# A change to a kernel

A Trainium2 kernel in Tile. Each change is traced through the code before it is run; then its result is given, and at the end why.

## The inputs

From the reference program:

~~~python
D_MODEL = 1024
BATCH = 1
SEQ = 1024
DEPTH = 2
A_HEADS = 4
A_KEY_DIM = 128
A_VAL_DIM = 128
A_KEY_WIDTH = A_HEADS * A_KEY_DIM
A_WIDTH = A_HEADS * A_VAL_DIM
HGRN_CHUNK = 64
B_WIDTH = D_MODEL - A_WIDTH
B_BLOCKS = 8
B_BLOCK_DIM = B_WIDTH // B_BLOCKS
B_CONV = 4
RG_C = 8.0
C_HEADS = 16
C_HEAD_DIM = D_MODEL // C_HEADS
Q_BLOCK = 128
D_FF = 2816
FFN_CONV = 3
EPS = 1e-6
N_EVEN = (DEPTH + 1) // 2
N_ODD = DEPTH // 2
EVEN_SIZES = (A_KEY_WIDTH, A_KEY_WIDTH, A_WIDTH, A_WIDTH, B_WIDTH, B_WIDTH)
EVEN_IN = sum(EVEN_SIZES)
ODD_SIZES = (D_MODEL, D_MODEL, D_MODEL, C_HEADS)
ODD_IN = sum(ODD_SIZES)
kernel_name = 'hybrid_hgrn2_rglru_fox_convffn'
_drawn_inputs = setup_inputs
def setup_inputs(seed: int = 0) -> dict:
    key = jax.random.key(seed)
    ks = jax.random.split(key, 20)
    f32 = jnp.float32
    nrm = jax.random.normal
    a0 = jax.random.uniform(ks[11], (N_EVEN, B_WIDTH), f32, 0.9 ** (1.0 / RG_C), 0.999 ** (1.0 / RG_C))
    return {
        'x': nrm(ks[0], (BATCH, SEQ, D_MODEL), f32),
        'norm_gains': 1.0 + 0.1 * nrm(ks[1], (DEPTH, 4, D_MODEL), f32),
        'even_w_in': nrm(ks[2], (N_EVEN, D_MODEL, EVEN_IN), f32) * D_MODEL ** -0.5,
        'hgrn_lb_logits': 0.1 * nrm(ks[3], (DEPTH + 1, A_KEY_WIDTH), f32),
        'hgrn_norm': 1.0 + 0.1 * nrm(ks[4], (N_EVEN, A_WIDTH), f32),
        'rg_conv_w': nrm(ks[5], (N_EVEN, B_CONV, B_WIDTH), f32) * B_CONV ** -0.5,
        'rg_conv_b': 0.01 * nrm(ks[6], (N_EVEN, B_WIDTH), f32),
        'rg_wa': nrm(ks[7], (N_EVEN, B_BLOCKS, B_BLOCK_DIM, B_BLOCK_DIM), f32) * B_BLOCK_DIM ** -0.5,
        'rg_ba': 0.01 * nrm(ks[8], (N_EVEN, B_WIDTH), f32),
        'rg_wx': nrm(ks[9], (N_EVEN, B_BLOCKS, B_BLOCK_DIM, B_BLOCK_DIM), f32) * B_BLOCK_DIM ** -0.5,
        'rg_bx': 0.01 * nrm(ks[10], (N_EVEN, B_WIDTH), f32),
        'rg_lambda': jnp.log(a0) - jnp.log1p(-a0),
        'even_w_out': nrm(ks[12], (N_EVEN, A_WIDTH + B_WIDTH, D_MODEL), f32) * (A_WIDTH + B_WIDTH) ** -0.5,
        'odd_w_in': nrm(ks[13], (N_ODD, D_MODEL, ODD_IN), f32) * D_MODEL ** -0.5,
        'fox_f_bias': jax.random.uniform(ks[14], (N_ODD, C_HEADS), f32, 1.0, 5.0),
        'odd_w_out': nrm(ks[15], (N_ODD, D_MODEL, D_MODEL), f32) * D_MODEL ** -0.5,
        'ffn_w_up': nrm(ks[16], (DEPTH, D_MODEL, 2 * D_FF), f32) * D_MODEL ** -0.5,
        'ffn_conv_w': nrm(ks[17], (DEPTH, FFN_CONV, 2 * D_FF), f32) * FFN_CONV ** -0.5,
        'ffn_conv_b': 0.01 * nrm(ks[18], (DEPTH, 2 * D_FF), f32),
        'ffn_w_down': nrm(ks[19], (DEPTH, D_FF, D_MODEL), f32) * D_FF ** -0.5,
    }
def setup_inputs(seed=0):
    import zlib
    import numpy as np
    out = dict(_drawn_inputs(seed))
    spreads = {}
    factors = {'hgrn_lb_logits': 8.0, 'rg_ba': 34.946, 'rg_bx': 25.755, 'ffn_conv_b': 4.76}
    for name, (base, spread) in spreads.items():
        noise = np.random.default_rng([zlib.crc32(name.encode()), seed]).standard_normal(out[name].shape)
        drawn = base * np.exp(spread * noise) if base else spread * noise
        out[name] = __import__('jax').numpy.asarray(drawn.astype(out[name].dtype))
    for name, factor in factors.items():
        out[name] = (out[name] * factor).astype(out[name].dtype)
    return out
~~~

## The kernel

This version passes the check below. Parts that the changes do not touch are left out, as marked.

~~~python
from contextlib import ExitStack
import concourse.bass as bass
import concourse.tile as tile
from concourse import mybir
from concourse.masks import make_identity
from concourse._compat import with_exitstack
F32 = mybir.dt.float32
F32R = mybir.dt.float32r
I32 = mybir.dt.int32
BF16 = mybir.dt.bfloat16
U8 = mybir.dt.uint8
AF = mybir.ActivationFunctionType
# ... lines 13 to 16 left out
P = 128
D = 1024
T = 1024
KT = D // P
HT = 512
NH = T // HT
DFF = 2816
FT = DFF // P
EPS = 1e-6
NEG = -3.0e38
# ... lines 27 to 32 stand in the diff
def hybrid_kernel(
# ... lines 34 to 58 stand in the diff
    act, dve, pe, pool = nc.scalar, nc.vector, nc.tensor, nc.gpsimd
    const = ctx.enter_context(tc.tile_pool(name="const", bufs=1))
    dram = ctx.enter_context(tc.tile_pool(name="dram", bufs=1, space=DRAM))
    hpool = ctx.enter_context(tc.tile_pool(name="hpool", bufs=4))
# ... lines 63 to 65 left out
    wp = ctx.enter_context(tc.tile_pool(name="wp", bufs=4))
    small = ctx.enter_context(tc.tile_pool(name="small", bufs=3))
    psp = ctx.enter_context(tc.tile_pool(name="psp", bufs=2, space=PSUM))
    low = [False]
    def slot(name, shape=(P, D), dt=F32):
        return spool.tile(list(shape), dt, tag="s4", name=name)
    def half_slot(name, shape=(P, HT), dt=F32):
        return mpool.tile(list(shape), dt, tag="s2", name=name)
    def bank(name):
        return psp.tile([P, HT], F32, tag="b4", name=name, bufs=4)
    def pj():
        return psp.tile([P, HT], F32, tag="pj", name="pj")
    def tr():
        return psp.tile([P, 4, P], F32, tag="tr", name="tr")
    def scoped(name, bufs, space=None):
        kw = {} if space is None else {"space": space}
        return tc.tile_pool(name=name, bufs=bufs, reuse_waits="tile", **kw)
    x_rows = [x[0, t * P : (t + 1) * P, :] for t in range(8)]
    out_rows = [out[0, t * P : (t + 1) * P, :] for t in range(8)]
    mids = [
# ... lines 86 to 88 left out
    ident = const.tile([P, P], F32, name="ident")
    make_identity(nc, ident)
    def rsqrt(v, n, tagp):
        y = small.tile([P, n], F32, tag=f"ry{n}", name=f"ry_{tagp}")
        c = small.tile([P, n], F32, tag=f"rc{n}", name=f"rc_{tagp}")
        dve.tensor_scalar(
            out=y.bitcast(I32), in0=v.bitcast(I32), scalar1=-0.5, scalar2=float(0x5F3759DF),
            op0=ALU.mult, op1=ALU.add,
        )
        for _ in range(3):
            dve.tensor_tensor(out=c, in0=y, in1=y, op=ALU.mult)
            dve.scalar_tensor_tensor(out=c, in0=c, scalar=-0.5, in1=v, op0=ALU.mult, op1=ALU.mult)
            dve.scalar_tensor_tensor(out=y, in0=c, scalar=1.5, in1=y, op0=ALU.add, op1=ALU.mult)
        return y
# ... lines 103 to 111 left out
    def load_split(src, a, alloc=None):
        b = HT // a
        raw = rawp.tile([P, a, b], F32, tag="raw", name="raw")
        nc.sync.dma_start(out=raw, in_=src)
        if alloc is None:
            hl = wp.tile([P, 2, a, b], F32R, tag="hl", name="hl")
        else:
            hl = alloc([P, 2, a, b])
        act.copy(hl[:, 0], raw)
        (pool if low[0] else dve).tensor_tensor(out=hl[:, 1], in0=raw, in1=hl[:, 0].bitcast(F32), op=ALU.subtract)
        return hl
    def split(hi, lo, src):
        act.copy(hi, src)
        dve.tensor_tensor(out=lo, in0=src, in1=hi.bitcast(F32), op=ALU.subtract)
    def mm3(o, wh, wl, xh, xl, start, stop):
# ... lines 127 to 135 stand in the diff
            w = wt[k // 4]
            mm3(o, w[:, 0, k % 4], w[:, 1, k % 4], hh[:, k, :], hl[:, k, :], k == 0, k == KT - 1)
            yield
    def proj_cols(o, wt, h, half):
        for _ in proj_steps(o, wt, h, half):
            pass
    def new_h():
        return [
            tuple(hpool.tile([P, KT, HT], F32R, tag="hT", name=f"h{s}{i}") for s in "hl")
            for i in range(NH)
        ]
    def gain_bcast(l, i):
# ... lines 148 to 154 stand in the diff
        ss = small.tile([P, n], F32, tag=f"m{n}", name="ss")
        srcs = parts if isinstance(parts, list) else [parts]
        if len(srcs) == 2:
            dve.tensor_tensor(out=ss, in0=srcs[0], in1=srcs[1], op=ALU.add)
            dve.tensor_scalar(out=ss, in0=ss, scalar1=1.0 / D, scalar2=EPS, op0=ALU.mult, op1=ALU.add)
# ... lines 160 to 173 stand in the diff
                cs = slice(q * HT, (q + 1) * HT)
                dve.scalar_tensor_tensor(
                    out=hts[i][:, cs], in0=xts[i][:, cs], scalar=rs[:, i : i + 1], in1=g[q],
                    op0=ALU.mult, op1=ALU.mult,
                )
        return hts
    def turn_rows(ts, hts, h):
        for t, ht in zip(ts, hts):
            hh, hl = h[t // 4]
            c0 = (t % 4) * P
            for q in range(2):
                tp = tr()
                for k in range(4):
                    pe.transpose(tp[:, k, :], ht[:, (4 * q + k) * P : (4 * q + k + 1) * P], ident)
                split(hh[:, 4 * q : 4 * q + 4, c0 : c0 + P], hl[:, 4 * q : 4 * q + 4, c0 : c0 + P], tp)
    def pre_norm(ts, xts, g, h):
        turn_rows(ts, norm_rows(xts, g), h)
    def tok_proj(half, tiles, wsrc, xsrc, gpost, dst, tail, early, passes=((0, 1, 2, 3),), beside=None, part=None, kept={}):
# ... lines 192 to 204 left out
        acc = {tt: bank("dn") for tt in range(4)}
# ... lines 206 to 218 left out
        def gains(tts):
            for tt in tts:
                dve.tensor_tensor(out=y1[tt][:, HT:], in0=acc[tt], in1=gpost[1], op=ALU.mult)
        for ps in passes:
            if part:
                acc = dict(enumerate([pj(), pj()] + [tr().rearrange("p a b -> p (a b)") for _ in range(2)]))
                product(1, acc, [nk - 1])
            else:
                acc = {tt: bank("dn") for tt in ps}
# ... lines 228 to 231 left out
            for n in range(0, len(ps), 2):
                tts = ps[n : n + 2]
                xts = []
# ... lines 235 to 237 left out
                rs = moments(len(tts), [ss0[:, cols], ss1[:, cols]])
                if not early:
                    gains(tts)
                for i, tt in enumerate(tts):
                    xt = slot("xt")
# ... lines 243 to 254 left out
                tail([4 * half + tt for tt in tts], xts)
    def tail_to(hn, g):
        return lambda ts, xts: pre_norm(ts, xts, g, hn)
    def ffn(l, h, xsrc, dst, tail):
        gpost = gain_bcast(l, 3)
        cw = cws[l]
        for half in range(NH):
            acts = []
            for f in range(FT):
                low[0] = f < 4
# ... lines 265 to 271 stand in the diff
                    act.activation(
                        out=y, in_=u, func=AF.Identity, scale=cw[:, 2, c : c + 1], bias=cw[:, 3, c : c + 1]
                    )
                    for d in (1, 2):
                        wcol = cw[:, 2 - d, c : c + 1]
                        dve.scalar_tensor_tensor(
                            out=y[:, d:], in0=u[:, : HT - d], scalar=wcol, in1=y[:, d:],
                            op0=ALU.mult, op1=ALU.add,
                        )
                        if half:
                            dve.scalar_tensor_tensor(
                                out=y[:, :d], in0=halo[:, c, 2 - d :], scalar=wcol, in1=y[:, :d],
                                op0=ALU.mult, op1=ALU.add,
# ... lines 285 to 287 left out
                    conv.append(y)
                gt, vl = conv
                act.activation(out=gt, in_=gt, func=AF.Gelu_apprx_tanh)
                dve.tensor_tensor(out=gt, in0=gt, in1=vl, op=ALU.mult)
# ... lines 292 to 298 stand in the diff
            room = [hpool.tile([P, 4, 2, 1, HT], F32R, tag="hT", name="wk") for _ in range(4)]
            kept = {}
            def keep(k):
                if k < 16:
                    kept[k] = load_split(wsrc(k, 1), 1, lambda shape: room[k // 4][:, k % 4])
            tok_proj(half, acts, wsrc, xsrc, gpost, dst, tail, False, passes=PASSES, beside=keep, kept=kept)
# ... lines 305 to 321 stand in the diff
    later = []
    def after(n, fn):
        later.append([n, fn])
    def run_later(force=False):
        for it in later:
            it[0] -= 1
        while later:
            due = [it for it in later if force or it[0] <= 0]
            if not due:
                break
            for it in due:
# ... lines 333 to 356 stand in the diff
        dve.tensor_tensor(out=mx, in0=mx, in1=lbv[:, 2], op=ALU.max)
        ex = small.tile([P, 3, 4], F32, tag="ex", name="ex", bufs=1)
        for i in range(3):
            dve.tensor_tensor(out=ex[:, i], in0=lbv[:, i], in1=mx, op=ALU.subtract)
        act.activation(out=ex, in_=ex, func=AF.Exp)
        dve.tensor_tensor(out=mx, in0=ex[:, 0], in1=ex[:, 1], op=ALU.add)
        dve.tensor_tensor(out=mx, in0=mx, in1=ex[:, 2], op=ALU.add)
        dve.reciprocal(out=mx, in_=mx)
        dve.tensor_tensor(out=mx, in0=ex[:, 0], in1=mx, op=ALU.mult)
        for i, (a, b) in enumerate(((0.5, 0.5), (-0.5, 0.5), (0.5, -0.5))):
            dve.tensor_scalar(out=fgc[:, i], in0=mx, scalar1=a, scalar2=b, op0=ALU.mult, op1=ALU.add)
        for dst, src in ((hg, vec[:, 12:16]), (rba, vec[:, 36:40]), (rbx, vec[:, 40:44])):
            dve.tensor_scalar(out=dst, in0=src, scalar1=0.5, scalar2=None, op0=ALU.mult)
    def decay_vectors():
        lam = vec[:, 44:48]
        e = small.tile([P, 4], F32, tag="se", name="se", bufs=1)
        a1 = small.tile([P, 4], F32, tag="sa", name="sa", bufs=1)
        a2 = small.tile([P, 4], F32, tag="sb", name="sb", bufs=1)
        dve.scalar_tensor_tensor(out=e, in0=lam, scalar=-1.0, in1=lam, op0=ALU.mult, op1=ALU.min)
        act.activation(out=e, in_=e, func=AF.Exp)
        log1p_into(sph, e, a1, a2)
        dve.tensor_scalar(out=a1, in0=lam, scalar1=-1.0, scalar2=0.0, op0=ALU.mult, op1=ALU.max)
# ... lines 379 to 409 stand in the diff
        pool.affine_select(
            out=mtmp, in_=mtmp, pattern=[[64, 2], [1, 64]], compare_op=ALU.is_ge, fill=0.0,
            base=0, channel_multiplier=-1,
        )
        pool.affine_select(
            out=mtmp, in_=mtmp, pattern=[[-64, 2], [0, 64]], compare_op=ALU.is_ge, fill=0.0,
            base=0, channel_multiplier=1,
        )
        for i in range(4):
            dve.tensor_copy(mask[:, i, :], mtmp.rearrange("p a b -> p (a b)"))
        for z in scz:
            pool.memset(z, 0.0)
    def hgrn_blocks(hd):
        tiles = {}
        c0, c1, n1 = (fgc[:, i, hd : hd + 1] for i in range(3))
        prev = [None]
        def both(nm):
            if nm not in tiles:
# ... lines 428 to 434 stand in the diff
                decays(slice(0, 2))
        def decays(hs_):
            fg, k1, kh, b = (both(nm)[:, hs_].rearrange("p h c -> p (h c)") for nm in ("fg", "k1", "kh", "b"))
            n = hs_.stop - hs_.start
            dve.tensor_scalar(out=kh, in0=fg, scalar1=n1, scalar2=c1, op0=ALU.mult, op1=ALU.add)
            dve.tensor_scalar(out=fg, in0=fg, scalar1=c1, scalar2=c0, op0=ALU.mult, op1=ALU.add)
            act.activation(out=fg, in_=fg, func=AF.Ln)
            for i in range(n):
                cs = slice(i * HT, (i + 1) * HT)
                dve.tensor_tensor_scan(b[:, cs], rst, fg[:, cs], 0.0, ALU.mult, ALU.add)
            act.activation(out=fg, in_=b, func=AF.Exp)
            act.activation(out=k1, in_=b, func=AF.Exp, scale=-1.0)
            dve.tensor_tensor(out=k1, in0=k1, in1=kh, op=ALU.mult)
            b3 = b.rearrange("p (n c) -> p n c", c=64)
            dve.tensor_tensor(out=b3, in0=b3[:, :, 63:64].to_broadcast([P, 8 * n, 64]), in1=b3, op=ALU.subtract)
            act.activation(out=b, in_=b, func=AF.Exp)
            dve.tensor_tensor(out=kh, in0=kh, in1=b, op=ALU.mult)
            def turn(half):
                kT = tr()
                for i in range(4):
                    pe.transpose(kT[:, i, :], both("kh")[:, half, i * P : (i + 1) * P], ident)
                act.copy(both("kt")[:, half], kT.rearrange("p a b -> p (a b)"))
# ... lines 457 to 469 stand in the diff
                    pe.transpose(t[:, i, :], vT[:, i * P : (i + 1) * P], ident)
# ... lines 471 to 477 stand in the diff
            kt, v = (t.rearrange("p (a b) -> p a b", b=P) for t in (kt, v))
            st = tr()
            for i in range(4):
                cs = slice(i * P, (i + 1) * P)
                pe.matmul(st[:, i, :], k1[:, cs], q[:, cs], start=True, stop=True)
            sc = scz[half]
            dve.copy_predicated(sc, mask, st)
            ups = [bank("u").rearrange("p (a b) -> p a b", b=P) for _ in range(2)]
            for n in range(8):
                r0 = 64 * (n % 2)
                pe.matmul(
                    ups[n % 2][:, n // 2, :], kt[r0 : r0 + 64, n // 2, :], v[r0 : r0 + 64, n // 2, :],
                    start=True, stop=True,
                )
            states = []
            for n in range(8):
                states.append(prev[0])
                if n % 4 == 0:
                    sg4 = half_slot("S", (P, 4, P))
                s = sg4[:, n % 4, :]
                u = ups[n % 2][:, n // 2, :]
                if prev[0] is None:
                    dve.tensor_copy(s, u)
                else:
                    dve.scalar_tensor_tensor(
                        out=s, in0=prev[0], scalar=fg[:, 64 * n + 63 : 64 * n + 64], in1=u,
                        op0=ALU.mult, op1=ALU.add,
                    )
                prev[0] = s
            after(8, lambda: combine(half, states))
        def combine(half, states):
            q, sg, sc = both("q")[:, half], both("sg")[:, half], scz[half]
            v = both("v")[:, half].rearrange("p (a b) -> p a b", b=P)
            om = bank("om").rearrange("p (a b) -> p a b", b=P)
            for i in range(4):
                pe.matmul(om[:, i, :], sc[:, i, :], v[:, i, :], start=True, stop=False, skip_group_check=True)
                for e2 in range(2):
# ... lines 515 to 517 left out
                    c0 = i * P + 64 * e2
# ... lines 519 to 524 left out
            ss = small.tile([P, 4], F32, tag="ss4", name="ss4")
            dve.tensor_reduce(out=ss, in_=on, axis=AX.X, op=ALU.add)
            dve.tensor_scalar(out=ss, in0=ss, scalar1=1.0 / P, scalar2=EPS, op0=ALU.mult, op1=ALU.add)
            rs = rsqrt(ss, 4, "hg")
            dve.tensor_tensor(out=on, in0=om, in1=rs.unsqueeze(2).to_broadcast([P, 4, P]), op=ALU.mult)
            def finish():
                oT = tr()
                for i in range(4):
                    pe.transpose(oT[:, i, :], on[:, i, :], ident)
                dve.scalar_tensor_tensor(
                    out=sg, in0=sg, scalar=1.0, in1=oT.rearrange("p a b -> p (a b)"), op0=ALU.add, op1=ALU.mult
                )
                m = mix[hd][half] = slot("mix", (P, 2, HT), F32R)
                g_c = hg[:, hd : hd + 1]
                act.mul(m[:, 0], sg, g_c)
                dve.scalar_tensor_tensor(
# ... lines 541 to 556 stand in the diff
                dve.scalar_tensor_tensor(
                    out=xf[:, d:], in0=o[:, : HT - d], scalar=wcol, in1=xf[:, d:], op0=ALU.mult, op1=ALU.add
                )
                if half:
                    dve.scalar_tensor_tensor(
                        out=xf[:, :d], in0=rh[:, c, 3 - d :], scalar=wcol, in1=xf[:, :d],
                        op0=ALU.mult, op1=ALU.add,
                    )
            if not half:
# ... lines 566 to 572 stand in the diff
            if not half:
                return
            ra, ix, a, w = (t.rearrange("p h c -> p (h c)") for t in (gas, gxs, xfs, ws))
            dve.scalar_tensor_tensor(out=ix, in0=ix, scalar=1.0, in1=a, op0=ALU.add, op1=ALU.mult)
            act.activation(out=a, in_=ra, func=AF.Exp, scale=spn[:, cc], bias=spn[:, cc])
            act.activation(out=ra, in_=ra, func=AF.Tanh, scale=sph[:, cc], bias=sph[:, cc])
            dve.tensor_tensor(out=w, in0=a, in1=a, op=ALU.mult)
            dve.scalar_tensor_tensor(out=w, in0=w, scalar=1.0, in1=ra, op0=ALU.add, op1=ALU.mult)
            act.activation(out=w, in_=w, func=AF.Sqrt)
# ... lines 582 to 637 stand in the diff
    tail = tail_to(h2, gain_bcast(0, 2))
# ... lines 639 to 649 stand in the diff
    zd = dram.tile([16, T], F32, tag="zd", name="zd")
    gs = {}
    def gate_setup():
# ... lines 653 to 666 stand in the diff
            base=0, channel_multiplier=-1,
        )
        pool.affine_select(
# ... lines 670 to 672 left out
        onr = gs["crs"][:, 4, :]
        pool.tensor_copy(onr, ones)
# ... lines 675 to 677 left out
    def gate_logits(half):
        wf = gs["wf"]
        o = pj()
        hh, hl = h3[half]
        for k in range(KT):
            pe.matmul(o, wf[:, k, :], hh[:, k, :], start=(k == 0), stop=False)
            pe.matmul(o, wf[:, k, :], hl[:, k, :], start=False, stop=(k == KT - 1))
        zt = half_slot("zt", (16, HT))
        act.copy(zt, o[32:48, :])
# ... lines 687 to 693 stand in the diff
        log1p_into(ls, e, s1, s2)
        dve.tensor_scalar(out=z, in0=z, scalar1=0.0, scalar2=None, op0=ALU.min)
        dve.scalar_tensor_tensor(out=ls, in0=ls, scalar=-2.0, in1=z, op0=ALU.mult, op1=ALU.add)
        dve.tensor_tensor_scan(s1, ones, ls, 0.0, ALU.mult, ALU.add)
    def gate_rows():
        s1, pfx, c, crs = gs["seg"][2], gs["seg"][6], gs["seg"][7], gs["crs"]
        off = pj()
        pe.matmul(off[:, 0:2], pfx, s1[:, P - 2 : P], start=True, stop=True)
        offs = small.tile([P, 1], F32, tag="offs", name="offs", bufs=1)
# ... lines 703 to 719 left out
        if (par, nm) not in bufs:
# ... lines 721 to 737 left out
    def evac_k(j, half, o):
        cs = slice(half * HT, (half + 1) * HT)
        k1, k2 = proj[j]["k"]
# ... lines 741 to 747 left out
    def evac_v(j, half, o):
        vT = half_slot("vT")
        act.copy(vT, o)
        vs = proj[j]["v"]
        def finish():
            t = tr() if j == 7 else pj().rearrange("p (a b) -> p a b", b=P)
            for i in range(4):
                pe.transpose(t[:, i, :], vT[:, i * P : (i + 1) * P], ident)
            kb = slice(4 * half, 4 * half + 4)
            for i in range(2):
                mine, oth = MINE[i], MINE[1 - i]
                split(vs[i][:, kb, mine], vs[i][:, kb, oth], t[:, :, mine])
            if half:
# ... lines 761 to 767 stand in the diff
        def fetch(nm):
# ... lines 769 to 775 stand in the diff
                fetch(nm)
        for nm, half in order:
            if nm not in ws:
                fetch(nm)
            o = bank("pr") if j == 0 and nm == "q" else pj()
            for _ in proj_steps(o, ws[nm], h3, half):
                run_later()
                yield
            EVAC[nm](j, half, o)
            if nm == "k" and half:
# ... lines 786 to 789 left out
        for nm, src in (("q", qa), ("k", ka)):
# ... lines 791 to 795 left out
    def attention():
        groups = [(j, i, g4) for j in range(8) for i, g4 in (GORD if j < 7 else GLAST)]
        units, pieces = [], []
        for gi, (j, i, g4) in enumerate(groups):
            first = len(units)
# ... lines 801 to 812 left out
        outs = {}
        pend = []
        def score(gi, b, c0):
            j, i, g4 = groups[gi]
            q1, q2 = (proj[j]["q"][n][i] for n in range(2))
            k1, k2 = (proj[j]["k"][n][i] for n in range(2))
            nk = (b + 1) * P
            qs = slice(b * P, nk)
            st = prs[gi].setdefault(b, {"lgs": []})
            if c0 == 0:
                st["nm"] = small.tile([P, 2], F32, tag="nm", name="nm", bufs=6)
                st["sm"] = small.tile([P, 2], F32, tag="sm", name="sm", bufs=6)
                st["p"] = slot("pl") if b >= 4 else half_slot("ps")
            nm, sm, p = st["nm"], st["sm"], st["p"]
# ... lines 827 to 866 left out
        def weigh_unit(gi, u, pt, n):
# ... lines 868 to 886 left out
            if last:
# ... lines 888 to 890 left out
                c0 = 256 * (g4 % 2)
                nc.sync.dma_start(out=od[j][g4 // 2][mine, c0 : c0 + 256], in_=ot[mine, :])
        at = 0
        for n in range(len(units) + 1):
            while at < len(pieces) and pieces[at][0] <= n:
                _, gi, b, c0 = pieces[at]
# ... lines 897 to 899 left out
            if n < len(units):
                yield groups[units[n][0]][0], "t", n
                pend.append(turn_unit(*units[n]))
            if len(pend) == 2 or n == len(units):
                yield groups[pend[0][0]][0], "w", n
                weigh_unit(*pend.pop(0))
    ms = [[None] * 8 for _ in range(NH)]
    part = []
    EARLY = 2
    def load_mix(half, j):
        m = ms[half][j] = slot("m1", (P, 2, HT), F32R)
        oj = rawp.tile([P, HT], F32, tag="raw", name="oj")
# ... lines 912 to 919 stand in the diff
        def fetch():
# ... lines 921 to 927 stand in the diff
            if k == 0:
                acc = [pj() for _ in range(2)]
            if len(ready) < len(turns):
                fetch()
            w, m = ready[n], ms[0][k]
            for i in range(2):
                ah, al = (m[:, e, (t0 + i) * P : (t0 + i + 1) * P] for e in range(2))
                mm3(acc[i], ah, al, w[:, 0, 0], w[:, 1, 0], k == 0, k == 6)
                yield
# ... lines 937 to 944 left out
        for _ in early_out():
# ... lines 946 to 950 left out
        for _ in range(n):
# ... lines 952 to 955 left out
    first = project(0, [(nm, half) for half in range(NH) for nm in "qkv"])
# ... lines 957 to 959 left out
    def tail_attention(ts, xts):
        hts = norm_rows(xts, g3)
# ... lines 962 to 974 left out
    for _ in first:
# ... lines 976 to 1001 left out
    low[0] = False
    h4 = new_h()
    gpost = gain_bcast(1, 1)
    tail = tail_to(h4, gain_bcast(1, 2))
# ... lines 1006 to 1022 stand in the diff
    import concourse.tile as _tile
    from concourse import mybir as _mybir
# ... lines 1025 to 1032 stand in the diff
        dt = _mybir.dt.from_np(_np.dtype(dtype))
        args.append(nc.dram_tensor(f"out_{i}_dram", shape, dt, kind="ExternalOutput").ap())
    with _tile.TileContext(nc) as tc:
        hybrid_kernel(tc, *args)
# ... lines 1037 to 1039 left out
~~~

## The check

Each version is built for the chip and then run in the instruction-level simulator with its race detector on. The run must end, and the outputs must be finite and agree with the reference within bounds. A version can fail by a data race, a semaphore race, a deadlock, NaN or inf, wrong values, a read of memory that it has not written, or a refusal by the build. The simulator fills memory that was never written with NaN and refuses most reads of bytes that still belong to an earlier tile. Tile gives a tile its slot at its first write; tiles of one tag take their slots in the order in which the code first writes them, while other ready work may be reordered; a deadlock over slots is found when the kernel is built. The race detector takes semaphore waits and drains, with what follows from them, as order. Queue order serves between TensorE's matmuls and transposes, except in the row-tile case below; on another engine it does not order a compute instruction's write after an earlier compute instruction's read, whatever the distance. It also counts as data races, when nothing orders them, two engines on one PSUM bank and 32-partition quadrant, reads included; two matmuls from different row tiles of one tiling mode into one bank and quadrant; and two Pool instructions in which different Q7 cores both read or both write the same 16 partitions, the cores being counted from each operand's start partition. A wait on an engine's compute instruction covers its earlier compute instructions. Most reads of SBUF or PSUM bytes last written under another tensor's name are refused, padding included.

## Change 1, to the kernel above

~~~diff
--- before.py
+++ after.py
@@ -27,6 +27,7 @@
 NSLOT = 23
 NHALF = 11
 KDEL, SDEL, GDEL, YDEL = 26, 8, 14, 20
+SPREAD = 3
 ALT = ("query",)
 PASSES = ((0, 1), (2,), (3,))
 @with_exitstack
@@ -34,25 +35,21 @@
     ctx: ExitStack,
     tc: tile.TileContext,
     x: bass.AP,
-    norm_gains: bass.AP,
-    even_w_in: bass.AP,
-    hgrn_lb_logits: bass.AP,
-    hgrn_norm: bass.AP,
-    rg_conv_w: bass.AP,
-    rg_conv_b: bass.AP,
-    rg_wa: bass.AP,
-    rg_ba: bass.AP,
-    rg_wx: bass.AP,
-    rg_bx: bass.AP,
-    rg_lambda: bass.AP,
-    even_w_out: bass.AP,
-    odd_w_in: bass.AP,
-    fox_f_bias: bass.AP,
-    odd_w_out: bass.AP,
-    ffn_w_up: bass.AP,
-    ffn_conv_w: bass.AP,
-    ffn_conv_b: bass.AP,
-    ffn_w_down: bass.AP,
+    x_cols: bass.AP,
+    gains: bass.AP,
+    gain_cols: bass.AP,
+    vecs: bass.AP,
+    conv: bass.AP,
+    fox_bias: bass.AP,
+    w_first: bass.AP,
+    w_mix: bass.AP,
+    w_gates: bass.AP,
+    w_out0: bass.AP,
+    w_qkv: bass.AP,
+    w_forget: bass.AP,
+    w_out1: bass.AP,
+    w_up: bass.AP,
+    w_down: bass.AP,
     out: bass.AP,
 ):
     nc = tc.nc
@@ -127,9 +124,8 @@
         pe.matmul(o, wh, xh, start=start, stop=False)
         pe.matmul(o, wh, xl, start=False, stop=False)
         pe.matmul(o, wl, xh, start=False, stop=stop)
-    def load_cols(w, c0, alloc=None):
-        wr = w[:, c0 : c0 + P].rearrange("(k p) c -> p k c", p=P)
-        return [load_split(wr[:, 4 * i : 4 * i + 4, :], 4, alloc) for i in range(2)]
+    def load_cols(w, alloc=None):
+        return [load_split(w[i].rearrange("p (k c) -> p k c", k=4), 4, alloc) for i in range(2)]
     def proj_steps(o, wt, h, half):
         hh, hl = h[half]
         for k in range(KT):
@@ -148,7 +144,7 @@
         gs = []
         for n in range(2):
             g = half_slot(f"gain{l}{i}")
-            nc.gpsimd.dma_start(out=g, in_=norm_gains[l, i, n * HT : (n + 1) * HT].partition_broadcast(P))
+            nc.gpsimd.dma_start(out=g, in_=gains[l, i, n * HT : (n + 1) * HT].partition_broadcast(P))
             gs.append(g)
         return gs
     def moments(n, parts):
@@ -160,14 +156,14 @@
         else:
             dve.tensor_scalar(out=ss, in0=srcs[0], scalar1=1.0 / D, scalar2=EPS, op0=ALU.mult, op1=ALU.add)
         return rsqrt(ss, n, "m")
-    def norm_rows(xts, g, inplace=False):
+    def norm_rows(xts, g):
         n = len(xts)
         ss = small.tile([P, n], F32, tag=f"ss{n}", name="ss")
         hts = []
         for i in range(n):
-            ht = half_slot("sq", (P, D), BF16) if inplace else slot("ht")
+            ht = slot("ht")
             act.activation(out=ht, in_=xts[i], func=AF.Square, accum_out=ss[:, i : i + 1])
-            hts.append(xts[i] if inplace else ht)
+            hts.append(ht)
         rs = moments(n, ss)
         for i in range(n):
             for q in range(2):
@@ -265,7 +261,7 @@
                 conv = []
                 for s in range(2):
                     c = s * FT + f
-                    wt = load_cols(ffn_w_up[l], c * P)
+                    wt = load_cols(w_up[l, c])
                     u = pj()
                     proj_cols(u, wt, h, half)
                     y = half_slot("cv")
@@ -292,7 +288,7 @@
                 a = slot("act", (P, 2, HT), F32R)
                 split(a[:, 0], a[:, 1], gt)
                 acts.append(a)
-            wsrc = lambda k, nh: ffn_w_down[l, k * P : (k + 1) * P, nh * HT : (nh + 1) * HT].unsqueeze(1)
+            wsrc = lambda k, nh: w_down[l, k * P : (k + 1) * P, nh * HT : (nh + 1) * HT].unsqueeze(1)
             if l == 0 or half == 0:
                 tok_proj(half, acts, wsrc, xsrc, gpost, dst, tail, True)
                 continue
@@ -305,17 +301,17 @@
     fgc = const.tile([P, 3, 4], F32, name="fgc")
     hvec = const.tile([P, 16], F32, name="hvec")
     vec = const.tile([P, 48], F32, name="vec")
+    gcol = const.tile([P, KT], F32, name="gcol")
     sph = const.tile([P, 4], F32, name="sph")
     spn = const.tile([P, 4], F32, name="spn")
     cws = [const.tile([P, 4, 2 * FT], F32, name=f"cw{l}") for l in range(2)]
+    ones = const.tile([P, P], F32, name="ones")
     fb = const.tile([16, 1], F32, name="fb")
     halo = const.tile([P, 2 * FT, 2], F32, name="halo")
     rh = const.tile([P, 4, 3], F32, name="rh")
     mask = const.tile([P, 4, P], U8, name="mask")
-    rst = const.tile([P, HT], BF16, name="rst")
     cmask = const.tile([P, P], U8, name="cmask")
     negs = const.tile([P, P], F32, name="negs")
-    bdw = [const.tile([P, P], F32, name=f"bd{n}") for n in range(2)]
     hg, rba, rbx = (hvec[:, 4 * i : 4 * i + 4] for i in range(3))
     cvw = vec[:, 16:32].rearrange("p (r h) -> p r h", r=4)
     cvb = vec[:, 32:36]
@@ -333,24 +329,6 @@
                 later.remove(it)
                 it[1]()
     def mixer_vectors():
-        vt = half_slot("vt", (P, P))
-        pool.memset(vt, 0.0)
-        srcs = [
-            (hgrn_lb_logits.rearrange("r (h p) -> (r h) p", p=P), 12),
-            (hgrn_norm.rearrange("r (h p) -> (r h) p", p=P), 4),
-            (rg_conv_w[0].rearrange("r (h p) -> (r h) p", p=P), 16),
-            (rg_conv_b.rearrange("r (h p) -> (r h) p", p=P), 4),
-            (rg_ba.rearrange("r (h p) -> (r h) p", p=P), 4),
-            (rg_bx.rearrange("r (h p) -> (r h) p", p=P), 4),
-            (rg_lambda.rearrange("r (h p) -> (r h) p", p=P), 4),
-        ]
-        r = 0
-        for s, n in srcs:
-            nc.sync.dma_start(out=vt[r : r + n, :], in_=s)
-            r += n
-        tv = tr()[:, 0, :]
-        pe.transpose(tv, vt, ident)
-        dve.tensor_copy(vec, tv[:, :48])
         lbv = vec[:, 0:12].rearrange("p (r h) -> p r h", r=3)
         mx = small.tile([P, 4], F32, tag="mx", name="mx", bufs=1)
         dve.tensor_tensor(out=mx, in0=lbv[:, 0], in1=lbv[:, 1], op=ALU.max)
@@ -379,31 +357,9 @@
         dve.scalar_tensor_tensor(out=sph, in0=sph, scalar=2.0, in1=a1, op0=ALU.mult, op1=ALU.add)
         dve.tensor_scalar(out=sph, in0=sph, scalar1=4.0, scalar2=None, op0=ALU.mult)
         dve.tensor_scalar(out=spn, in0=sph, scalar1=-1.0, scalar2=None, op0=ALU.mult)
-    def conv_vectors():
-        for l in range(2):
-            for j in range(2):
-                ct = half_slot("ct", (P, P))
-                pool.memset(ct, 0.0)
-                for i in range(2):
-                    tap = 2 * j + i
-                    s = ffn_conv_w[l, tap] if tap < 3 else ffn_conv_b[l]
-                    nc.gpsimd.dma_start(
-                        out=ct[i * 2 * FT : (i + 1) * 2 * FT, :], in_=s.rearrange("(f p) -> f p", p=P)
-                    )
-                def turn(l=l, j=j, ct=ct):
-                    tv = tr()[:, 0, :]
-                    pe.transpose(tv, ct, ident)
-                    dve.tensor_copy(
-                        cws[l][:, 2 * j : 2 * j + 2, :], tv[:, : 4 * FT].rearrange("p (i f) -> p i f", i=2)
-                    )
-                after(16 + 4 * l + 2 * j, turn)
-        nc.gpsimd.dma_start(out=fb, in_=fox_f_bias.rearrange("o c -> c o"))
-    w_in = even_w_in[0]
     mix = [[None] * NH for _ in range(8)]
     h = new_h()
     scz = [half_slot("scz", (P, 4, P)) for _ in range(NH)]
-    for w in bdw:
-        pool.memset(w, 0.0)
     def masks():
         mtmp = half_slot("mtmp", (P, 2, 64))
         pool.memset(mtmp, 1.0)
@@ -428,7 +384,9 @@
                 tiles[nm] = slot(nm, (P, NH, HT))
             return tiles[nm]
         def forget(half, o):
-            act.activation(out=both("fg")[:, half], in_=o, func=AF.Tanh, scale=0.5)
+            fg = both("fg")[:, half]
+            scaled(fg, o, half)
+            act.activation(out=fg, in_=fg, func=AF.Tanh, scale=0.5)
             if hd == 0:
                 decays(slice(half, half + 1))
             elif half:
@@ -457,13 +415,14 @@
             for i in range(n):
                 after(KDEL + 2 * i, lambda half=hs_.start + i: turn(half))
         def query(half, o):
-            q = both("q")[:, half]
-            act.activation(out=q, in_=o, func=AF.Tanh, scale=0.5)
-            dve.scalar_tensor_tensor(out=q, in0=q, scalar=1.0, in1=o, op0=ALU.add, op1=ALU.mult)
+            q, y = both("q")[:, half], half_slot("s")
+            scaled(y, o, half)
+            act.activation(out=q, in_=y, func=AF.Tanh, scale=0.5)
+            dve.scalar_tensor_tensor(out=q, in0=q, scalar=1.0, in1=y, op0=ALU.add, op1=ALU.mult)
             dve.scalar_tensor_tensor(out=q, in0=q, scalar=0.5, in1=both("fg")[:, half], op0=ALU.mult, op1=ALU.mult)
         def value(half, o):
             vT = half_slot("s")
-            act.copy(vT, o)
+            scaled(vT, o, half)
             def turn():
                 t = tr()
                 for i in range(4):
@@ -471,7 +430,9 @@
                 act.copy(both("v")[:, half], t.rearrange("p a b -> p (a b)"))
             after(4, turn)
         def gate(half, o):
-            act.activation(out=both("sg")[:, half], in_=o, func=AF.Tanh, scale=0.5)
+            sg = both("sg")[:, half]
+            scaled(sg, o, half)
+            act.activation(out=sg, in_=sg, func=AF.Tanh, scale=0.5)
             after(SDEL, lambda: scores(half))
         def scores(half):
             fg, k1, q, kt, v = (both(nm)[:, half] for nm in ("fg", "k1", "q", "kt", "v"))
@@ -541,16 +502,17 @@
                     out=m[:, 1], in0=sg, scalar=g_c, in1=m[:, 0].bitcast(F32), op0=ALU.mult, op1=ALU.subtract
                 )
             after(10, finish)
-        return [(512, forget), (0, query), (1024, value), (1536, gate)]
+        return [(4 + hd, forget), (hd, query), (8 + hd, value), (12 + hd, gate)]
     hs = {}
     def rg_x(c):
         cc = slice(c, c + 1)
-        for w, src in zip(bdw, (rg_wa, rg_wx)):
-            for i in range(2):
-                nc.gpsimd.dma_start(out=w[64 * i : 64 * i + 64, 64 * i : 64 * i + 64], in_=src[0, 2 * c + i])
+        bdw = const.tile([P, 2, P], F32, tag="bdw", name="bdw")
+        nc.gpsimd.dma_start(out=bdw, in_=w_gates[c].rearrange("p (a b) -> p a b", a=2))
         xfs, gas, gxs, ws = (slot(n, (P, NH, HT)) for n in ("xf", "ga", "gx", "w"))
         def conv(half, o):
-            xf = xfs[:, half]
+            xf, y = xfs[:, half], half_slot("s")
+            scaled(y, o, half)
+            o = y
             act.activation(out=xf, in_=o, func=AF.Identity, scale=cvw[:, 3, cc], bias=cvb[:, cc])
             for d in (1, 2, 3):
                 wcol = cvw[:, 3 - d, cc]
@@ -566,7 +528,7 @@
                 dve.tensor_copy(rh[:, c, :], o[:, HT - 3 :])
             after(GDEL, lambda: gates(half))
         def gates(half):
-            for gts, w, bias in ((gas, bdw[0], rba), (gxs, bdw[1], rbx)):
+            for gts, w, bias in ((gas, bdw[:, 0], rba), (gxs, bdw[:, 1], rbx)):
                 gp = bank("gp")
                 pe.matmul(gp, w, xfs[:, half], start=True, stop=True)
                 act.activation(out=gts[:, half], in_=gp, func=AF.Tanh, scale=0.5, bias=bias[:, cc])
@@ -582,56 +544,114 @@
             dve.scalar_tensor_tensor(out=w, in0=w, scalar=0.5, in1=ix, op0=ALU.mult, op1=ALU.mult)
             dve.tensor_tensor_scan(ix, a, w, 0.0, ALU.mult, ALU.add)
             hs[c] = gxs
-        return [(2048, conv)]
+        return [(16 + c, conv)]
     def rg_y(c):
         def gelu(half, o):
             gy = half_slot("s")
-            act.activation(out=gy, in_=o, func=AF.Gelu_apprx_tanh)
+            scaled(gy, o, half)
+            act.activation(out=gy, in_=gy, func=AF.Gelu_apprx_tanh)
             def finish():
                 dve.tensor_tensor(out=gy, in0=gy, in1=hs[c][:, half], op=ALU.mult)
                 m = mix[4 + c][half] = slot("mix", (P, 2, HT), F32R)
                 split(m[:, 0], m[:, 1], gy)
             after(YDEL, finish)
-        return [(2560, gelu)]
+        return [(20 + c, gelu)]
     def block(evac, halves, wt, new=pj):
         for half in halves:
             o = new()
             for _ in proj_steps(o, wt, h, half):
                 run_later()
             evac(half, o)
-    g = gain_bcast(0, 0)
+    rb = slot("rb", (P, NH, HT))
+    def scaled(y, o, half):
+        dve.tensor_tensor(out=y, in0=o, in1=rb[:, half], op=ALU.mult)
+    def load_x(half, k, acc):
+        xr = half_slot("xr")
+        nc.sync.dma_start(out=xr, in_=x_cols[k * P : (k + 1) * P, half * HT : (half + 1) * HT])
+        hh, hl = h[half]
+        g = gcol[:, k : k + 1]
+        act.mul(hh[:, k, :], xr, g)
+        dve.scalar_tensor_tensor(
+            out=hl[:, k, :], in0=xr, scalar=g, in1=hh[:, k, :].bitcast(F32), op0=ALU.mult, op1=ALU.subtract
+        )
+        if k == 0:
+            act.activation(out=acc, in_=xr, func=AF.Square)
+            return
+        act.activation(out=xr, in_=xr, func=AF.Square)
+        pool.tensor_tensor(out=acc, in0=acc, in1=xr, op=ALU.add)
+    def root_squares(half, acc):
+        st = tr()
+        for t in range(4):
+            pe.matmul(st[:, t, 0:2], acc[:, t * P : (t + 1) * P], ones[:, 0:2], start=True, stop=True)
+        ss = small.tile([P, 4], F32, tag="rx", name="rx")
+        dve.tensor_scalar(out=ss, in0=st[:, :, 0], scalar1=1.0 / D, scalar2=EPS, op0=ALU.mult, op1=ALU.add)
+        rs = rsqrt(ss, 4, "x")
+        for t in range(4):
+            dve.tensor_scalar(
+                out=acc[:, t * P : (t + 1) * P], in0=ident, scalar1=rs[:, t : t + 1], scalar2=None, op0=ALU.mult
+            )
+        def spread():
+            o = tr().rearrange("p a b -> p (a b)")
+            pe.matmul(o, ones, acc, start=True, stop=True)
+            act.copy(rb[:, half], o)
+        return spread
+    nc.scalar.dma_start(out=gcol, in_=gain_cols)
+    pool.memset(ones, 1.0)
+    rst = half_slot("rst", (P, HT), BF16)
     pool.memset(rst, 1.0)
     pool.memset(rst.rearrange("p (n c) -> p n c", c=64)[:, :, 0:1], 0.0)
-    xts = []
-    for t in range(8):
-        xt = slot("xt")
-        nc.sync.dma_start(out=xt, in_=x_rows[t])
-        xts.append(xt)
     order = [(hgrn_blocks, 1), (hgrn_blocks, 2), (hgrn_blocks, 3)]
     order += [(fn, c) for c in range(4) for fn in (rg_x, rg_y)]
-    with tc.manual_schedule(engines={nc.tensor.engine}):
-        ts = lambda n: range(2 * n, 2 * n + 2)
-        rows = lambda n: norm_rows(xts[2 * n : 2 * n + 2], g, True)
-        for n in ((0,), (1,), (2, 3)):
-            turn_rows(n, norm_rows(xts[n[0] : n[-1] + 1], g, True), h)
-        rest = [rows(n) for n in (2, 3)]
-        mixer_vectors()
+    with tc.manual_schedule(engines={nc.tensor.engine, nc.sync.engine}):
+        accs = [half_slot("acc") for _ in range(NH)]
+        ws = []
+        for k in range(KT):
+            ws.append(load_split(w_first[k].rearrange("p (b c) -> p b c", b=4), 4, lambda s: slot("w0", s, F32R)))
+            load_x(0, k, accs[0])
         blocks = hgrn_blocks(0)
-        low[0] = True
-        ws = [load_cols(w_in, col, None if n < 2 else lambda s: slot("w0", s, F32R)) for n, (col, _) in enumerate(blocks)]
-        low[0] = False
-        masks()
-        for half in range(NH):
-            for n, (col, evac) in enumerate(blocks):
-                block(evac, [half], ws[n], (lambda: bank("py")) if evac.__name__ in ALT else pj)
-                if half == 0 and n in (2, 3):
-                    turn_rows(ts(n), rest[n - 2], h)
+        def first(n, half, o):
+            hh, hl = h[half]
+            for k in range(KT):
+                w = ws[k]
+                mm3(o, w[:, 0, n], w[:, 1, n], hh[:, k, :], hl[:, k, :], k == 0, k == KT - 1)
+                yield
+        outs = [bank("py") for _ in blocks]
+        steps = [first(n, 0, o) for n, o in enumerate(outs)]
+        for k in range(KT):
+            for st in steps:
+                next(st)
+            if k == 6:
+                spread = root_squares(0, accs[0])
+                for k2 in range(KT):
+                    load_x(1, k2, accs[1])
+        nc.sync.dma_start(out=vec, in_=vecs)
+        for n, (_, evac1) in enumerate(blocks):
+            o = bank("py") if n and evac1.__name__ in ALT else pj()
+            for k, _ in enumerate(first(n, 1, o)):
+                run_later()
+                if n == 0 and k == SPREAD:
+                    spread()
+                    mixer_vectors()
+                    masks()
+                    for (_, evac), o0 in zip(blocks, outs):
+                        evac(0, o0)
+                if n == 1 and k == SPREAD:
+                    spread = root_squares(1, accs[1])
+            if n == 1:
+                spread()
+                evac2(1, o2)
+            if n == 0:
+                evac2, o2 = evac1, o
+            else:
+                evac1(1, o)
         for fn, i in order:
             if fn is hgrn_blocks and i == 1:
-                conv_vectors()
+                for l in range(2):
+                    nc.gpsimd.dma_start(out=cws[l], in_=conv[l].rearrange("p (j f) -> p j f", j=4))
+                nc.gpsimd.dma_start(out=fb, in_=fox_bias)
                 decay_vectors()
             for col, evac in fn(i):
-                block(evac, range(NH), load_cols(w_in, col + i * P), (lambda: bank("py")) if fn is rg_y or evac.__name__ in ALT else pj)
+                block(evac, range(NH), load_cols(w_mix[col]), (lambda: bank("py")) if fn is rg_y or evac.__name__ in ALT else pj)
         run_later(True)
     h2 = new_h()
     gpost = gain_bcast(0, 1)
@@ -639,11 +659,10 @@
     for half in range(NH):
         tok_proj(
             half, [mix[k][half] for k in range(8)],
-            lambda k, nh: even_w_out[0, k * P : (k + 1) * P, nh * HT : (nh + 1) * HT].unsqueeze(1),
+            lambda k, nh: w_out0[k * P : (k + 1) * P, nh * HT : (nh + 1) * HT].unsqueeze(1),
             x_rows, gpost, mids[0], tail, half == 0,
         )
     h3 = new_h()
-    w_in1 = odd_w_in[0]
     od = [[dram.tile([P, HT], F32, tag=f"od{j}_{i}", name=f"od{j}_{i}") for i in range(NH)] for j in range(8)]
     qa = dram.tile([16, 4, T], F32, tag="qa", name="qa")
     ka = dram.tile([16, 4, T], F32, tag="ka", name="ka")
@@ -653,14 +672,13 @@
         segs = slot("segs", (P, 8, P))
         gs["seg"] = [segs[:, i, :] for i in range(8)]
         gs["crs"] = slot("crs", (P, 5, P), F32R)
-        ones, pfx = gs["seg"][5], gs["seg"][6]
+        pfx = gs["seg"][6]
         prefix = pfx.rearrange("p (a b) -> p a b", b=8)
         wf = gs["wf"] = slot("wf", (P, KT, P), F32R)
         wr = rawp.tile([P, KT, 16], F32, tag="raw", name="wfr")
-        nc.sync.dma_start(out=wr, in_=w_in1[:, 3072:3088].rearrange("(k p) c -> p k c", p=P))
+        nc.sync.dma_start(out=wr, in_=w_forget.rearrange("p (k c) -> p k c", k=KT))
         pool.memset(wf.bitcast(F32), 0.0)
         split(wf[:, :, 0:16], wf[:, :, 32:48], wr)
-        pool.memset(ones, 1.0)
         pool.memset(prefix, 1.0)
         pool.affine_select(
             out=prefix, in_=prefix, pattern=[[8, 16], [1, 8]], compare_op=ALU.is_gt, fill=0.0,
@@ -687,7 +705,7 @@
         dve.scalar_tensor_tensor(out=zt, in0=o[0:16, :], scalar=fb, in1=zt, op0=ALU.add, op1=ALU.add)
         nc.sync.dma_start(out=zd[:, half * HT : (half + 1) * HT], in_=zt)
     def gate_sums():
-        z, e, s1, s2, ls, ones = gs["seg"][:6]
+        z, e, s1, s2, ls = gs["seg"][:5]
         nc.sync.dma_start(out=z, in_=zd.rearrange("h (s c) -> (h s) c", c=P))
         dve.scalar_tensor_tensor(out=e, in0=z, scalar=-1.0, in1=z, op0=ALU.mult, op1=ALU.min)
         act.activation(out=e, in_=e, func=AF.Exp)
@@ -761,7 +779,7 @@
                 proj[j]["ready"] = True
         after(4, finish)
     EVAC = {"q": evac_q, "k": evac_k, "v": evac_v}
-    COL = {"q": 0, "k": D, "v": 2 * D}
+    COL = {"q": 0, "k": 8, "v": 16}
     def project(j, order):
         pr = proj[j] = {"ready": False, "scores": False}
         ws = {}
@@ -769,7 +787,7 @@
             alloc = None
             if j == 0 and nm == "v":
                 alloc = lambda shape: slot("w0", shape, F32R)
-            ws[nm] = load_cols(w_in1, COL[nm] + j * P, alloc)
+            ws[nm] = load_cols(w_qkv[COL[nm] + j], alloc)
             pr[nm] = qkv_slots(j % 2, nm)
         if j == 0:
             for nm in "qkv":
@@ -912,8 +930,8 @@
         nc.sync.dma_start(out=oj, in_=od[j][half])
         act.copy(m[:, 0], oj)
         pool.tensor_tensor(out=m[:, 1], in0=oj, in1=m[:, 0].bitcast(F32), op=ALU.subtract)
-    def w_out1(k, nh):
-        return odd_w_out[0, k * P : (k + 1) * P, nh * HT : (nh + 1) * HT].unsqueeze(1)
+    def out1(k, nh):
+        return w_out1[k * P : (k + 1) * P, nh * HT : (nh + 1) * HT].unsqueeze(1)
     def early_out():
         turns = [(t0, k) for t0 in (0, 2) for k in range(7)]
         ready = []
@@ -921,7 +939,7 @@
             t0, k = turns[len(ready)]
             if t0 == 0:
                 load_mix(0, k)
-            ready.append(load_split(w_out1(k, 1), 1))
+            ready.append(load_split(out1(k, 1), 1))
         for _ in range(EARLY):
             fetch()
         for n, (t0, k) in enumerate(turns):
@@ -1006,17 +1024,54 @@
     load_mix(0, 7)
     for half in range(NH):
         tok_proj(
-            half, ms[half], w_out1, mids[1], gpost, mids[2], tail, half == 0,
+            half, ms[half], out1, mids[1], gpost, mids[2], tail, half == 0,
             beside=(lambda k: load_mix(1, k)) if half == 0 else None,
             part=part if half == 0 else None,
         )
     ffn(1, h4, mids[2], out_rows, lambda ts, xts: None)
 _INS = [
-    "x", "norm_gains", "even_w_in", "hgrn_lb_logits", "hgrn_norm", "rg_conv_w", "rg_conv_b", "rg_wa", "rg_ba",
-    "rg_wx", "rg_bx", "rg_lambda", "even_w_out", "odd_w_in", "fox_f_bias", "odd_w_out", "ffn_w_up",
-    "ffn_conv_w", "ffn_conv_b", "ffn_w_down",
+    "x", "x_cols", "gains", "gain_cols", "vecs", "conv", "fox_bias", "w_first", "w_mix", "w_gates", "w_out0", "w_qkv",
+    "w_forget", "w_out1", "w_up", "w_down",
 ]
 _OUTS = [((1, 1024, 1024), "float32")]
+def _layout(inputs):
+    import numpy as np
+    a = {k: np.asarray(v) for k, v in inputs.items()}
+    x = a["x"]
+    w0, w1, up = a["even_w_in"][0], a["odd_w_in"][0], a["ffn_w_up"]
+    def blocks(w):
+        lead, n = w.shape[:-2], w.shape[-1]
+        w = w.reshape(*lead, 2, 4, P, n // P, P)
+        d = len(lead)
+        return w.transpose(*range(d), d + 3, d, d + 2, d + 1, d + 4).reshape(*lead, n // P, 2, P, 4 * P)
+    rows = [
+        a["hgrn_lb_logits"], a["hgrn_norm"], a["rg_conv_w"][0], a["rg_conv_b"], a["rg_ba"], a["rg_bx"],
+        a["rg_lambda"],
+    ]
+    gates = np.zeros((4, P, 2, P), x.dtype)
+    for n, w in enumerate((a["rg_wa"][0], a["rg_wx"][0])):
+        for i in range(8):
+            r = slice(64 * (i % 2), 64 * (i % 2) + 64)
+            gates[i // 2, r, n, r] = w[i]
+    conv = np.concatenate([a["ffn_conv_w"], a["ffn_conv_b"][:, None]], 1)
+    return {
+        "x": x,
+        "x_cols": x[0].T,
+        "gains": a["norm_gains"],
+        "gain_cols": a["norm_gains"][0, 0].reshape(KT, P).T,
+        "vecs": np.concatenate([r.reshape(-1, P) for r in rows]).T,
+        "conv": conv.reshape(2, 4, 2 * FT, P).transpose(0, 3, 1, 2).reshape(2, P, 8 * FT),
+        "fox_bias": a["fox_f_bias"].T,
+        "w_first": w0.reshape(KT, P, 6, 4, P)[:, :, :4, 0][:, :, [1, 0, 2, 3]].reshape(KT, P, 4 * P),
+        "w_mix": blocks(w0),
+        "w_gates": gates.reshape(4, P, 2 * P),
+        "w_out0": a["even_w_out"][0],
+        "w_qkv": blocks(w1[:, : 3 * D]),
+        "w_forget": w1[:, 3 * D :].reshape(KT, P, 16).transpose(1, 0, 2).reshape(P, KT * 16),
+        "w_out1": a["odd_w_out"][0],
+        "w_up": blocks(up),
+        "w_down": a["ffn_w_down"],
+    }
 def kernel(**inputs):
     import numpy as _np
     import concourse.bacc as _bacc
@@ -1025,8 +1080,9 @@
     from concourse.bass_utils import run_bass_kernel_spmd as _run
     nc = _bacc.Bacc("TRN2", target_bir_lowering=False, num_devices=1)
     arrays, args = {}, []
+    laid = _layout(inputs)
     for name in _INS:
-        a = _np.ascontiguousarray(inputs[name])
+        a = _np.ascontiguousarray(laid[name])
         arrays[f"in_{name}_dram"] = a
         args.append(nc.dram_tensor(f"in_{name}_dram", a.shape, _mybir.dt.from_np(a.dtype), kind="ExternalInput").ap())
     for i, (shape, dtype) in enumerate(_OUTS):
~~~

### Trace

1. Hunks in order.
- Constants: `SPREAD = 3` is added; `KDEL, SDEL, GDEL, YDEL = 26, 8, 14, 20` stays.
- Signature: sixteen laid-out inputs replace the twenty.
- `load_cols`: reads `[2, P, 512]` blocks.
- `gain_bcast`, `norm_rows`: renamed source; the in-place form goes.
- `ffn`: takes `w_up[l, c]` and `w_down`.
- Constants pool: `gcol` and `ones` added; `rst` and both `bdw` tiles removed.
- `mixer_vectors`, `conv_vectors`: transposes replaced by DMAs of `vec` and `cws`.
- `forget`, `query`, `value`, `gate`, `conv`, `gelu`: scale by `rb` first; block numbers replace columns.
- `rg_x`: `bdw` becomes a one-buffer tag in `const`.
- New opening: `rb`, `load_x`, `root_squares`, `spread`, `w_first`, four `py` banks, delayed evacuations.
- Gate code uses the const `ones`; output weights are renamed.
- `_layout` is new, and the entries of `_INS` are replaced.

2. Layout of blocked weights. `blocks(w0)` reshapes 1024 x 3072 to (2, 4, 128, 24, 128) and transposes to (24, 2, 128, 4, 128). Entry [n, i, p, k, c] is row (4i+k)*128+p, column n*128+c, which is what `load_cols` expects. Head 1 forget is block 5 = columns 640 to 767, equal to the old 512+128. For `w_up` the lead is 2 and c = s*22+f stays below 44.

3. `w_first`. 3072 = 6*4*128; `[:, :, :4, 0]` takes head 0 of four sections, and `[1, 0, 2, 3]` puts forget first, query second. That matches `[(4 + hd, forget), (hd, query), ...]`. Shape [128, 512] becomes [128, 4, 128] and `w[:, 0, n]` is one stationary tile.

4. Vectors. 12+4+16+4+4+4+4 = 48 rows, transposed to [128, 48], so `vec[:, 44:48]` is still lambda. `conv` gives 4*44 = 176 = `8 * FT` columns. `gates[i // 2, r, n, r] = w[i]` places each 64 x 64 block on the diagonal and zeros elsewhere. `_INS` and the signature agree in order.

5. Is the norm arithmetic right? `pe.matmul(st[:, t, 0:2], acc[...], ones[:, 0:2])` sums 128 partitions for each token; the Pool additions had summed the eight k tiles. `acc` then becomes diag(rs), and `pe.matmul(o, ones, acc)` puts rs[token n] in column n of every partition. Since `x*g` is linear in the projection, scaling afterwards by `rb` is equal. Each `start=True` in `st` clears bits of the bank but not data, as the Trainium skill's PSUM page states, so the four columns survive for the read.

6. Are operands legal? `scaled` has one PSUM input and one SBUF input on VectorE. The Pool add has only SBUF operands. The `st`, `gp` and `spread` matmuls are within one bank (512 fp32). Nothing is refused here.

7. Banks: `outs` takes all four `b4` buffers. Query's half 1 bank is a fifth, requested at n = 1; `scaled(..., o0, 0)` for all four was issued at n = 0, k = 3, before it. No cycle. Forget half 1 sits in a `pj` until the end of n = 1, while n = 2 may use the other.

8. The single `bdw` buffer. `conv(1)` registers `gates(1)` with 14; `rg_y(c)` then makes 16 `run_later` calls, so the last reads of `bdw` are issued before `rg_x(c+1)` writes the next tile. This closes.

9. Slots. Tag s4 in the opening: 8 `w0`, `rb`, at most 8 head tiles = 17 of 23. Tag s2: `rst`, two `accs`, leaving 8 for rotating `xr`; all `xr` readers are issued with each load. The unseen `on` allocation aside, nothing here shows a cycle.

10. Now the delayed calls. In passing code half 0 evacuates at call counts 8 (forget), 16, 24, 32 (gate). `decays` registers `turn(0)` by `after(KDEL + 2 * i, ...)`, due 8+26 = 34. `gate` registers `scores(0)` by `after(SDEL, ...)`, due 32+8 = 40. So `kt` was written 6 calls before it was read.

11. What are the counts now? Half 0 matmuls run through `next(st)` with no `run_later`. At n = 0, k = 3, just after that call (count 4), the loop `for (_, evac), o0 in zip(blocks, outs): evac(0, o0)` runs all four. `forget(0)` calls `decays(slice(0, 1))` since hd is 0, and registers `turn(0)` due 4+26 = 30. `value(0)` registers its turn due 8. `gate(0)` registers `scores(0)` due 4+8 = 12.

12. Does anything bring `turn(0)` forward? `run_later` subtracts one per call and picks `it[0] <= 0`; in the opening region `force` is used only at the end. Count 12 is n = 1, k = 3: `scores(0)` runs, `turn(0)` still holds 18. It would run at count 30, n = 3, k = 5.

13. What does `scores(0)` read? `fg, k1, q, kt, v = (both(nm)[:, half] ...)`. `fg`, `k1`, `q` were written at count 4 and `v` at count 8. `both("kt")` has its only writer in `turn`: `act.copy(both("kt")[:, half], ...)`. So `both("kt")` makes a fresh tile here, and `pe.matmul(ups[n % 2][:, n // 2, :], kt[r0 : r0 + 64, n // 2, :], ...)` uses it as stationary operand with no write before it. Tile orders a read only after writes already in the code, and PE is in program order under `manual_schedule`. The later `turn(0)` copy is a write after this read, not its producer.

14. Is half 1 sound? `forget(1)` is evacuated at the end of n = 1 (count 16), so `turn(1)` is due 42. `gate(1)` ends at count 32, so `scores(1)` is due 40. It too reads `kt` two calls early, in a half no instruction has filled. For heads 1 to 3 the gap is old: forget(1) at 16 gives turns at 42 and 44, scores at 64. Only head 0 is broken.

15. Weighing. Layout, normalisation, banks and `bdw` reuse hold. The fault of steps 11 to 13 depends on the fixed call count, not on timing, so it occurs on every schedule. The `kt` bytes are unwritten when the state-update matmul reads them; NaN or wrong values would only be consequences. The forecast is a read of unwritten memory, whether noticed at build or in simulation.

Verdict before the run: it reads memory that it has not written, or goes out of bounds (chance of passing: 4 in 100).

### Result

The version read memory that it had not written, or went out of bounds.

~~~text
RuntimeError: Attempt to read data for sbuf tensor kt_502 (id: 79) accessed memory that's uninitialized
~~~

## Trying a fix

Steps 10 to 14 found it: `kt_502` is head 0's `kt` tile, which `scores(0)` reads at count 12 and `scores(1)` at 40, while `turn` is due at 30 and 42. Shortening head 0's `turn` delay to `SDEL - 2` makes those 10 and 22, leaving the `scores` calls in place.

~~~diff
--- before.py
+++ after.py
@@ -414,5 +414,5 @@
                 act.copy(both("kt")[:, half], kT.rearrange("p a b -> p (a b)"))
             for i in range(n):
-                after(KDEL + 2 * i, lambda half=hs_.start + i: turn(half))
+                after(KDEL + 2 * i if hd else SDEL - 2, lambda half=hs_.start + i: turn(half))
         def query(half, o):
             q, y = both("q")[:, half], half_slot("s")
~~~

Each half of head 0's `kt` is now copied before its `scores`: 10 before 12 and 22 before 40. The values' turns, at 8 and 28, are also in time. `turn(0)` takes one rotating `tr` bank, released by a copy that needs no later matmul. The scores keep their counts, so few tiles live longer. What remains is a wait cycle or slot shortage in left-out lines, or an error in the new layout hidden so far. Chance of passing: 84 in 100.

The patched version passed the check.

The pass confirms that both early reads of head 0's `kt` are gone, in the simulator; the patched version was not run on a chip. The patch cures the fault: each copy into `kt` now precedes its `scores`. It gives up `run_later` calls between head 0's `decays` and its transposes, 6 in place of 26; heads 1 to 3 keep `KDEL`. The shorter delay of `turn(1)` was not tested alone.

## Why change 1 failed

The rule is the check's own: no read of memory that has not been written. Tile cannot supply the missing order, since a wait needs a write already in the code, and `after` fixes that order by counting calls.

Before the change the evacuations of `forget` and `gate` for half 0 lay 24 calls apart. That distance made up for `KDEL` being 18 larger than `SDEL` and left 6 calls to spare. Issuing all four evacuations after one call took the distance away.

A chip would meet the fault as well: by the code, the state update would multiply whatever bytes lay in the slot. Not run.

The trace in hindsight. Steps 10 to 13 decided it, and their counts hold. Step 9's slot counts are short: s4 leaves out the `mix` tile that `finish` would take at call 30, and s2 leaves out the two `scz` tiles that `masks` writes, `mtmp`, the `s` tiles of `query` and `value`, and the `S` tiles of `scores`. The verdict does not rest on them. Step 14 named a second early read, `scores(1)` at 40 against `turn(1)` at 42; the count holds, though the run stopped on a `kt` read before it could show it, and the patched version does not have it (`turn(1)` at 22). The failing result alone leaves the closing on layout open. The patch touches only the delay of `turn`, so the pass supports the closings on layout, banks, `bdw` and slots in the simulator for the patched version. Step 9 left the unprinted `on` allocation open.

To carry over. When evacuations are batched or moved while their follow-up work is queued by a count of later calls, recompute the due call of every producer and consumer pair, for each half and for the special first head.
